# A change to a kernel

A Trainium2 kernel in raw Bass. Each change is traced through the code before it is run; then its result is given, and at the end why.

## The inputs

From the reference program:

~~~python
D_MODEL = 1024
BATCH = 1
SEQ = 256
DEPTH = 2
DEC_BATCH = 8
DEC_SEQ = 4
PAST_LEN = 256
PAGE_SIZE = 128
N_HEADS = 8
HEAD_DIM = D_MODEL // N_HEADS
IDX_HEADS = 8
IDX_DIM = 64
IDX_TOPK = 256
IDX_QBLOCK = 64
ATTN_SCALE = HEAD_DIM ** -0.5
ATTN_SPLITS = (N_HEADS * HEAD_DIM,
               2 * N_HEADS * HEAD_DIM,
               3 * N_HEADS * HEAD_DIM,
               3 * N_HEADS * HEAD_DIM + IDX_HEADS * IDX_DIM,
               3 * N_HEADS * HEAD_DIM + IDX_HEADS * IDX_DIM + IDX_DIM)
ATTN_IN = 3 * N_HEADS * HEAD_DIM + IDX_HEADS * IDX_DIM + IDX_DIM + IDX_HEADS
GM_CHUNK = 128
GM_WIDTH = D_MODEL
GM_GROUPS = 8
GM_GROUP_DIM = GM_WIDTH // GM_GROUPS
D_FF = 2816
N_EXPERTS = 8
TOP_K_EXPERTS = 2
D_FF_EXPERT = 3584
N_ATTN_LAYERS = (DEPTH + 1) // 2
N_GMLP_LAYERS = DEPTH // 2
EPS = 1e-6
NEG = -1e30
kernel_name = 'dsa_gmlp_hybrid_step'
~~~

The reference program's inputs, by name, type and shape:

~~~text
x_prompt: float32 [1, 256, 1024]
x_sample: float32 [8, 4, 1024]
cache_k: float32 [1, 20, 128, 8, 128]
cache_v: float32 [1, 20, 128, 8, 128]
cache_kidx: float32 [1, 20, 128, 64]
page_table: int32 [8, 2]
norm_mix: float32 [2, 1024]
norm_ffn: float32 [2, 1024]
attn_w_in: float32 [1, 1024, 3656]
attn_g_q: float32 [1, 128]
attn_g_k: float32 [1, 128]
attn_g_kidx: float32 [1, 64]
attn_w_out: float32 [1, 1024, 1024]
gm_w_in: float32 [1, 1024, 2048]
gm_ln_g: float32 [1, 1024]
gm_ln_b: float32 [1, 1024]
gm_w_s: float32 [1, 8, 128, 128]
gm_b_s: float32 [1, 8, 128]
gm_w_out: float32 [1, 1024, 1024]
ffn_w_gate: float32 [1, 1024, 2816]
ffn_w_up: float32 [1, 1024, 2816]
ffn_w_down: float32 [1, 2816, 1024]
moe_w_router: float32 [1, 1024, 8]
moe_w_gate: float32 [1, 8, 1024, 3584]
moe_w_up: float32 [1, 8, 1024, 3584]
moe_w_down: float32 [1, 8, 3584, 1024]
~~~

## The kernel

This version passes the check below. Parts that the changes do not touch are left out, as marked.

~~~python
import itertools
from contextlib import ExitStack
import concourse.bass as bass
from concourse import mybir
from concourse.alu_op_type import AluOpType as ALU
F32 = mybir.dt.float32
F32R = mybir.dt.float32r
I32 = mybir.dt.int32
ACT = mybir.ActivationFunctionType
AX = mybir.AxisListType
P = 128
D = 1024
# ... lines 13 to 15 left out
NS = NSEQ * TS
T = NP + NS
ROWS = [P, P, NS]
# ... lines 19 to 27 left out
CH = 512
NCH = DFE // CH
SLOT = KD * CH
RING = 7
EPS = 1e-6
NEG = -1e30
MARK = -3e38
# ... lines 35 to 38 left out
FAR = 1000.0
# ... lines 40 to 44 left out
HALF = SLOT // 2
# ... lines 46 to 50 left out
PER_ITEM = len(BODY)
HI = 2 * PER_ITEM
HPRO = 2 * len(PRO)
NH = 3
U0 = 2 * RING
# ... lines 56 to 62 left out
    def ap(self, name):
        return self.banks[self.index[name] % len(self.banks)]
# ... lines 65 to 77 left out
def build(nc, a, out):
# ... lines 79 to 81 left out
    def sb(name, shape, dt=F32, stack=None):
        return (stack or ctx).enter_context(nc.sbuf_tensor(name, shape, dt))
    def both(name, shape, stack=None):
        with ExitStack() as under:
            bits12 = sb(name + "_r", shape, F32R, stack=under)
        return sb(name, shape, stack=stack), bits12
    rings = [both(f"ring{i}", [P, SLOT]) for i in range(RING - 2)]
# ... lines 89 to 98 left out
    rings += [both(f"ring{i}", [P, SLOT]) for i in range(RING - 2, RING)]
    ring, ring_r = zip(*rings)
# ... lines 101 to 107 left out
    hT, hT_r = both("hT", [P, KD, T], trunk)
# ... lines 109 to 114 left out
    hE, hE_r = both("hE", [P, KD, T], under)
    under.close()
    tok = sb("tok", [P, 3, D], stack=early)
# ... lines 118 to 135 left out
    big, big_r = both("big", [P, 6 * CH], early)
# ... lines 137 to 146 left out
    so_sb = sb("so_sb", [P, 2, D], stack=under)
# ... lines 148 to 150 left out
    sb("vh_pad", [P, D // 4], stack=under)
    vh = sb("vh", [P, NV, D], F32R, stack=under)
# ... lines 153 to 168 left out
    hL, hL_r = both("hL", [P, KD, T], dense)
    ffn = ExitStack()
    hh = sb("hh", [P, NFB, T], F32R, stack=ffn)
    hhl, hhl_r = both("hhl", [P, NFB, T], ffn)
# ... lines 173 to 175 left out
    gv = sb("gv", [P, 3, D], stack=gm)
    gu = sb("gu", [P, KD, T], stack=gm)
    lng = sb("lng", [P, D], stack=gm)
    lnb = sb("lnb", [P, D], stack=gm)
# ... lines 180 to 187 left out
    dense.close()
    trunk.close()
    moe = ExitStack()
# ... lines 191 to 198 stand in the diff
    cnt_i = sb("cnt_i", [1, 1], I32, stack=moe)
    pick = sb("pick", [P, 3, P], F32R, stack=moe)
# ... lines 201 to 209 stand in the diff
    wk = sb("wk", [P, 3, 2 * E], stack=route)
    wr = sb("wr", [P, KD, E], stack=route)
    r8 = sb("r8", [P, 3, 8], stack=route)
    l8 = sb("l8", [P, 3, 8], stack=route)
    ex = sb("ex", [P, 3, E], stack=route)
    cden = sb("cden", [P, 3, 4], stack=route)
    pos = sb("pos", [P, 3, E], stack=route)
    cnt = sb("cnt", [P, 8], stack=route)
# ... lines 218 to 223 stand in the diff
    b_full, b_act, b_dve = sem("b_full"), sem("b_act"), sem("b_dve")
    A = Bank(banks[0:6], a_full, {"act": a_act, "dve": a_dve})
    B = Bank(banks[6:8], b_full, {"act": b_act, "dve": b_dve})
    w_in = [sem(f"w_in{i}") for i in range(RING)]
# ... lines 228 to 243 left out
    moe_zero, neg_m1, ex_ok, sel_ok, items_ok = (sem(n) for n in ("moe_zero", "neg_m1", "ex_ok", "sel_ok", "items_ok"))
    d_head, d_tail, p_tail, d_used = (sem(n) for n in ("d_head", "d_tail", "p_tail", "d_used"))
    h_head, h_tail, hh_head, hh_tail = (sem(n) for n in ("h_head", "h_tail", "hh_head", "hh_tail"))
    q_head, q_tail, q_used = sem("q_head"), sem("q_tail"), sem("q_used")
    t_full, pg_full, ga_full, sc_full = (sem(n) for n in ("t_full", "pg_full", "ga_full", "sc_full"))
    ro_full, xgr_ok = sem("ro_full"), sem("xgr_ok")
    heTh_ok, xgh_ok, hoh_ok, yh_ok = (sem(n) for n in ("heTh_ok", "xgh_ok", "hoh_ok", "yh_ok"))
    sg_ok, he_ok, heT_ok, xg_ok, pickT_ok, y_ok, pick_ok, sc_ok = (sem(n) for n in
        ("sg_ok", "he_ok", "heT_ok", "xg_ok", "pickT_ok", "y_ok", "pick_ok", "sc_ok"))
# ... lines 253 to 281 left out
    for half in range(2):
# ... lines 283 to 285 left out
        for half in range(2):
# ... lines 287 to 322 left out
    for half in range(2):
# ... lines 324 to 337 left out
        for half in range(2):
            A.add(("xo", m, half), "act")
    A.add("rt", "dve")
    for m in range(3):
        for half in range(2):
            A.add(("ho", m, half), "dve")
# ... lines 344 to 363 left out
        last = min(4 * i + 3, NFB - 1)
        stream += [(("fg", i), A.full(("fg", last))), (("fu", i), A.full(("fu", last)))]
    for half in range(2):
        for part in range(3):
# ... lines 368 to 373 left out
    slot, arrived_at, per_slot = {}, {}, [0] * RING
    for n, (name, _) in enumerate(stream):
        slot[name] = n % RING
        per_slot[n % RING] += 3 if name == "kiwi" else PAGES * 2 if name[0] in ("kp", "vp") else 1
        arrived_at[name] = (w_in[n % RING], 16 * per_slot[n % RING])
# ... lines 379 to 382 left out
    for half in range(2):
# ... lines 384 to 387 left out
    for half in range(2):
        for part in range(3):
            quarters += [(("fd", half, part), "rows", q) for q in range(min(8, NFB - 8 * part) // 2)]
    for half in range(2):
# ... lines 392 to 410 left out
    def value_page(n, ring=ring):
        return ring[slot["vp", n // 4]][:, D * (n % 4):D * (n % 4) + D]
    def value_heads(n):
        return vh[:, (n + 2) % NV, :]
    def of_pair(g, pg, e, part, bank=None):
# ... lines 416 to 420 left out
    def expert_slot(g):
        return (N0 + g) % RING
    def arrival(i, g):
        s = expert_slot(g)
# ... lines 425 to 430 stand in the diff
        return 2 * BODY.index((kind, c)) + h
    def after_half(i, p):
        return q_used, i * HI + (U0 + HPRO + p + 1)
    SCAT = {place(DOWN, 0) + 2 * k: k for k in range(6)}
    TURN_PICK = place(DOWN, 2)
    ROWS_OF = {place(GATE, 5): 0, place(UP, 5): 1}
# ... lines 437 to 443 stand in the diff
    assert PER_ITEM % RING == 0 and HI % NH == 0
    x_prompt, x_sample = a["x_prompt"][0], a["x_sample"].rearrange("b t d -> (b t) d")
    n_pool = a["cache_k"].shape[1]
# ... lines 447 to 461 left out
    def _(sp):
        sp.dma_start(pt_i[0:1, :], a["page_table"].rearrange("(o b) n -> o (b n)", o=1)).then_inc(pt_in, 16)
        for m in range(1, 3):
            src = x_prompt[P * m:P * m + P, :] if m < 2 else x_sample
            sp.dma_start(xin[0:ROWS[m], m, :], src).then_inc(x_in[m], 16)
        for n, (name, _) in enumerate(stream):
            if n >= RING:
                sp.wait_ge(*stream[n - RING][1])
            if n == 1:
                sp.wait_ge(par_in, 16 * 8)
            if n == 3:
                sp.wait_ge(pt_in, 16)
                for j in range(NSEQ * PAGES):
                    pg = sp.value_load(pt_i[0:1, j:j + 1], min_val=0, max_val=n_pool - 1)
                    sp.dma_start(kip[:, j, 0, :], a["cache_kidx"][0][bass.ds(pg, 1), :, :].rearrange("o s d -> (o s) d"))\
                      .then_inc(kip_in, 16)
            if n == RING - 2:
                sp.wait_ge(*A.full(("is", 5)))
                sp.wait_ge(*A.freed("wrep"))
                sp.wait_ge(*A.freed("isel"))
            s, got = n % RING, w_in[n % RING]
            if name == "qi":
                sp.dma_start(tile_cols(s, CH), cols(w_att, QI0, CH)).then_inc(got, 16)
            elif name == "kiwi":
                t = tile_cols(s, SMALLW)
                sp.dma_start(t[:, :, 0:ID], cols(w_att, KI0, ID)).then_inc(got, 16)
                sp.dma_start(t[:, :, ID:2 * ID], cols(w_att, KI0, ID)).then_inc(got, 16)
                sp.dma_start(t[:, :, 2 * ID:SMALLW], cols(w_att, WI0, IH)).then_inc(got, 16)
            elif name[0] in ("q", "k", "v"):
                c0 = {"q": Q0, "k": K0, "v": V0}[name[0]] + CH * name[1]
                sp.dma_start(tile_cols(s, CH), cols(w_att, c0, CH)).then_inc(got, 16)
            elif name[0] in ("kp", "vp"):
                for j in range(2 * PAGES):
                    pg = sp.value_load(pt_i[0:1, 4 * name[1] + j:4 * name[1] + j + 1], min_val=0, max_val=n_pool - 1)
                    src = cache[name[0]][bass.ds(pg, 1), :, :].rearrange("o s c -> (o s) c")
                    sp.dma_start(ring[s][:, D * j:D * j + D], src).then_inc(got, 16)
            elif name[0] == "wo":
                sp.dma_start(tile_cols(s, CH), cols(w_o, CH * name[1], CH)).then_inc(got, 16)
            elif name[0] in ("fg", "fu"):
                w = w_fg if name[0] == "fg" else w_fu
                width = min(CH, DFF - CH * name[1])
                sp.dma_start(tile_cols(s, width), cols(w, CH * name[1], width)).then_inc(got, 16)
            elif name[0] == "fd":
# ... lines 505 to 507 left out
                sp.dma_start(ring[s][:, 0:k * CH].rearrange("p (k f) -> p k f", k=k),
                             src.rearrange("(k p) f -> p k f", p=P)).then_inc(got, 16)
            elif name[0] in ("gv", "gu"):
                c0 = (D if name[0] == "gv" else 0) + CH * name[1]
                sp.dma_start(tile_cols(s, CH), cols(w_gi, c0, CH)).then_inc(got, 16)
            elif name[0] == "go":
                sp.dma_start(tile_cols(s, CH), cols(w_go, CH * name[1], CH)).then_inc(got, 16)
        def expert_tile(e, g, kind, c):
            s, got = expert_slot(g), w_in[expert_slot(g)]
            if kind != DOWN:
                w = a["moe_w_gate" if kind == GATE else "moe_w_up"][0]
                src = w[bass.ds(e, 1), :, CH * c:CH * c + CH].rearrange("o (k p) f -> p (o k) f", p=P)
                sp.dma_start(tile_cols(s, CH), src).then_inc(got, 16)
            else:
                chunks = a["moe_w_down"][0].rearrange("e (c f) d -> (e c) f d", c=NCH)
                sp.dma_start(ring[s][:].rearrange("p (k f) -> p k f", k=CH // P),
                             chunks[bass.ds(e * NCH + c, 1), :, :].rearrange("o (k p) f -> p (o k) f", p=P))\
                  .then_inc(got, 16)
        for g, (kind, c) in enumerate(PRO + BODY):
# ... lines 527 to 540 stand in the diff
        expert_body(last_item, LAST)
    @block.gpsimd
    def _(pool):
        done = [0]
        def link(ins):
            done[0] += 1
            ins.then_inc(pchain, 1)
            pool.wait_ge(pchain, done[0])
# ... lines 549 to 577 left out
        for part in range(2):
# ... lines 579 to 585 left out
        def tail_of(n):
            pool.wait_ge(d_head, n + 1)
            nc.gpsimd.tensor_tensor(in_tile(n, ring_r), in_tile(n), its_heads(n).bitcast(F32), ALU.subtract)\
# ... lines 589 to 596 left out
        select(sc1[:], ALU.is_ge, NEG, P, [[-1, NP]], 1).then_inc(masked, 1)
        pool.wait_ge(stored, 16 * 9)
        nc.gpsimd.memset(big_r[:, 2 * CH:6 * CH].bitcast(F32), 0.0).then_inc(stat_zero, 1)
        pool.wait_ge(*A.freed(("wst", 1)))
        select(wsT[:], ALU.is_ge, 0.0, 0, [[0, 8], [1, P]], -1).then_inc(ws_ok, 1)
# ... lines 602 to 607 stand in the diff
        nonlocal N_STORED
        done = [0]
        def link(ins):
            done[0] += 1
            ins.then_inc(achain, 1)
            act.wait_ge(achain, done[0])
        def copy(dst, src):
            return nc.scalar.activation(dst, src, ACT.Copy)
# ... lines 616 to 620 left out
        def heads_before(stop):
            while split[0] < stop:
# ... lines 623 to 627 left out
                copy(its_heads(n), in_tile(n)).then_inc(d_head, 1)
                split[0] += 1
        def h_heads(ready, seen, src=hL):
            for c in range(KD):
                act.wait_ge(ready, seen + c + 1)
                copy(hT_r[:, c, :], src[:, c, :]).then_inc(h_head, 1)
        start_counters(act, pickT_ok)
# ... lines 635 to 641 left out
        def squares_and_root(n, xt_ready):
# ... lines 643 to 645 left out
            nc.scalar.activation(rt[:], B.ap(("ssq", n))[:, 0:T], ACT.Sqrt, bias=epst[:, 0:1], scale=1.0 / D)\
# ... lines 647 to 652 left out
        def take_qi(p):
            act.wait_ge(*A.full(("qi", p)))
            bank = A.ap(("qi", p))
            for j in range(2):
                h, r = 2 * p + j, slice(ID * j, ID * j + ID)
                copy(qiz[r, h, :], bank[r, 0:T])
                last = copy(qix[r, :, h, :], bank[r, NP:T].rearrange("p (b t) -> p b t", t=TS))
# ... lines 660 to 662 left out
        nc.scalar.activation(rt[:], B.ap(("ssq", 0))[:, 0:T], ACT.Sqrt, bias=epst[:, 0:1], scale=1.0 / D)\
# ... lines 664 to 673 left out
        for q in range(4):
            act.wait_ge(*A.full(("kipt", q)))
            copy(kipT[:, 4 * q:4 * q + 4, :], A.ap(("kipt", q))[:].rearrange("p (a s) -> p a s", a=4)).then_inc(a_act, 1)
        def take_indexer(n):
            if n == 0:
                act.wait_ge(*A.full("kio"))
                kio = A.ap("kio")[:, 0:3 * P].rearrange("p (m d) -> p m d", m=3)
                copy(kitok[:, 0:2, :], kio[:, 0:2, 0:ID])
                copy(kitok[0:NS, 2, :], kio[0:NS, 2, 0:ID]).then_inc(a_act, 1)
# ... lines 683 to 691 left out
        for n in range(17):
# ... lines 693 to 706 left out
            if n == 9:
                act.wait_ge(*A.freed("kio"))
                for m in range(3):
                    store(rows_of(o_ki, m), kitok[0:ROWS[m], m, :])
        heads_before(F0)
        act.wait_ge(*A.full(("v", 2, 1)))
        for half in range(2):
            for m in range(3):
                r = ROWS[m]
                copy(tok[0:r, m, CH * half:CH * half + CH], A.ap(("v", m, half))[0:r, :]).then_inc(a_act, 1)
        act.wait_ge(*A.freed(("v", 2, 1)))
        for m in range(3):
            store(rows_of(o_v, m), tok[0:ROWS[m], m, :])
        for m in range(3):
            for half in range(2):
                act.wait_ge(*A.full(("kt", m, half)))
                r = ROWS[m]
                copy(ktok[0:r, m, CH * half:CH * half + CH], A.ap(("kt", m, half))[0:r, :]).then_inc(a_act, 1)
        act.wait_ge(*A.freed(("kt", 2, 1)))
        for m in range(3):
            store(rows_of(o_k, m), ktok[0:ROWS[m], m, :])
# ... lines 728 to 734 left out
        def take_kt(n):
# ... lines 736 to 738 left out
            copy(KT[:, n % 2, 0:4, :], A.ap(("ktr", n, 0))[:].rearrange("p (h s) -> p h s", h=4)).then_inc(a_act, 1)
        def value_head(n):
# ... lines 741 to 743 left out
            copy(value_heads(n), value_page(n)).then_inc(v_head, 1)
        def take_pair(i):
# ... lines 746 to 748 left out
            copy(so_sb[:, i % 2, 0:CH], A.ap(("ov", i, 0))[:]).then_inc(a_act, 1)
        take_kt(0)
        value_head(0)
        for b in range(NSEQ):
# ... lines 753 to 755 left out
            if 1 <= b <= NU:
# ... lines 757 to 760 left out
                copy(PT[:, u % 2, :], A.ap(("pt", u))[:]).then_inc(a_act, 1)
            if 2 * b + 2 < NPG:
                take_kt(2 * b + 2)
            if 2 <= b <= NU + 1:
# ... lines 765 to 768 left out
                copy(hT[:, hs[0]:hs[0] + nh, P * i:P * i + P],
# ... lines 770 to 772 left out
        copy(stS, B.ap("st")[:]).then_inc(b_act, 1)
        act.wait_ge(*B.full("stn"))
        copy(stN, B.ap("stn")[0:NS, 0:H * NS]).then_inc(b_act, 1)
# ... lines 776 to 780 left out
        for g in range(2):
            bank = A.ap(("spt", g))
            act.wait_ge(*A.full(("spt", g)))
            copy(own[:, P * g:P * g + P], bank[0:NS, 2 * P:3 * P])
            for pg in range(PAGES):
                for e in range(2):
                    last = copy(of_pair(g, pg, e, 0), of_pair(g, pg, e, 0, bank))
# ... lines 788 to 794 left out
        copy(hT[:, :, NP:T], B.ap("so")[:, 0:H * NS].rearrange("p (h q) -> p h q", h=H)).then_inc(b_act, 1)
        def hidden_head(f):
            act.wait_ge(*A.freed(("fu", f)))
            copy(hh[:, f, :], hhl[:, f, :]).then_inc(hh_head, 1)
# ... lines 799 to 815 left out
        act.dma_start(lng[:], a["gm_ln_g"][0:1, :].broadcast_to([P, D])).then_inc(gm_in, 16)
        act.dma_start(lnb[:], a["gm_ln_b"][0:1, :].broadcast_to([P, D])).then_inc(gm_in, 16)
# ... lines 818 to 821 left out
        for half in range(2):
            heads_before(GV0 + QU * half + QU + WD)
            for m in range(3):
                act.wait_ge(*A.full(("gv", m, half)))
                r = ROWS[m]
                nc.scalar.activation(gv[0:r, m, CH * half:CH * half + CH], A.ap(("gv", m, half))[0:r, :], ACT.Gelu)\
                  .then_inc(a_act, 1)
        for q in range(2):
            act.wait_ge(*A.full(("wst", q)))
            copy(wsT[:, 4 * q:4 * q + 4, :], A.ap(("wst", q))[:].rearrange("p (g i) -> p g i", g=4)).then_inc(a_act, 1)
# ... lines 832 to 846 left out
        for m in range(3):
            for half in range(2):
                act.wait_ge(*A.full(("xo", m, half)))
                r = ROWS[m]
                copy(xtok[0:r, m, CH * half:CH * half + CH], A.ap(("xo", m, half))[0:r, :]).then_inc(a_act, 1)
        for m in range(3):
            act.wait_ge(neg_m1, m + 1)
            nc.scalar.activation(ex[0:ROWS[m], m, :], lg[0:ROWS[m], m, 0:E], ACT.Exp,
                                 bias=cden[0:ROWS[m], m, 0:1]).then_inc(ex_ok, 1)
        for m in range(3):
# ... lines 857 to 863 stand in the diff
            copy(xgr[:, CH * half:CH * half + CH], bank[:]).then_inc(xgr_ok, 1)
        def take_gathered(bank, half):
            return copy(xgh[:, 4 * half:4 * half + 4, :], bank[:].rearrange("p (k s) -> p k s", k=4)).then_inc(xgh_ok, 1)
        def head(i, n):
            if n % 2 == 0:
                act.wait_ge(*arrival(i, n // 2))
            if n >= NH:
                act.wait_ge(q_used, i * HI + (U0 + n - NH + 1))
            copy(hi_buf(n), half_of(n // 2, n % 2)).then_inc(q_head, 1)
        def silu(i, c):
            nc.scalar.activation(he[:], banks[c % NCH % 2][:], ACT.Silu).then_inc(sg_ok, 1)
        def take_heT(i, c):
            act.wait_ge(t_full, i * NCH + (c + 1))
            copy(heTh[:], banks[6][:]).then_inc(heTh_ok, 1)
# ... lines 878 to 883 stand in the diff
            act.wait_ge(ga_full, half + 1)
            take_gathered(banks[6 + half], half)
        for n in range(NH, HPRO + 3):
            head(0, n)
            if n == HPRO:
                act.wait_ge(q_used, U0 + 2)
# ... lines 890 to 892 left out
        def act_body(i, tiles):
            halves = 2 * len(tiles)
            last = tiles is LAST
            for p in range(3, halves if last else halves + 3):
# ... lines 897 to 905 left out
                if p == TURN_PICK + 2:
                    act.wait_ge(pg_full, i + 1)
                    act.wait_ge(sc_full, i * 6 + 6)
                    copy(pickT[:, 0:T], banks[7][:, 0:T]).then_inc(pickT_ok, 1)
# ... lines 910 to 919 left out
            for half in range(2):
                copy(ysbh[:, CH * half:CH * half + CH], banks[4 + half][:]).then_inc(yh_ok, 1)
# ... lines 922 to 924 left out
        for m in range(3):
            act.wait_ge(sc_ok, last_item * 6 + (2 * m + 14))
            store(rows_of(o_y, m), xtok[0:ROWS[m], m, :])
        act.wait_ge(stored, 16 * N_STORED)
    @block.vector
    def _(dve):
        v = nc.vector
        done = [0]
        def link(ins):
            done[0] += 1
            ins.then_inc(chain, 1)
            dve.wait_ge(chain, done[0])
        split, turned = [VQ0], [KD]
        def tails_before(stop):
            while split[0] < stop:
                n = split[0]
                dve.wait_ge(d_head, n + 1)
                v.tensor_tensor(in_tile(n, ring_r), in_tile(n), its_heads(n).bitcast(F32), ALU.subtract)\
# ... lines 943 to 948 left out
        def norm(n, xt_ready, dst=None):
# ... lines 950 to 954 left out
            for c in range(KD):
                v.scalar_tensor_tensor(out=(hT if dst is None else dst)[:, c, :], in0=xT[:, c, :],
                                       scalar=gT[:, 8 * n + c:8 * n + c + 1],
                                       in1=rt[:], op0=ALU.mult, op1=ALU.mult).then_inc(h_ready, 1)
                if dst is hL and c >= 1:
# ... lines 960 to 966 stand in the diff
            dve.wait_ge(*A.full(("xt", c)))
            if c == 0:
                dve.wait_ge(*A.freed("par"))
            v.tensor_scalar(hE[:, c, :], A.ap(("xt", c))[:, 0:T], gT[:, c:c + 1], None, ALU.mult).then_inc(hg_ready, 1)
            v.tensor_copy(xT[:, c, :], A.ap(("xt", c))[:, 0:T]).then_inc(a_dve, 1)
# ... lines 972 to 980 left out
        def take_qi(p):
# ... lines 982 to 987 left out
            last.then_inc(a_dve, 1)
# ... lines 989 to 999 left out
        v.scalar_tensor_tensor(out=kiT[:], in0=A.ap("ki")[:, 0:T], scalar=gT[:, 34:35], in1=rt[:],
                               op0=ALU.mult, op1=ALU.mult).then_inc(a_dve, 1)
        dve.wait_ge(*A.full("wi"))
        v.tensor_scalar(wi[:], A.ap("wi")[:, 0:2 * IH].rearrange("p (m h) -> p m h", m=2), IH ** -0.5, None, ALU.mult)
        v.tensor_scalar(wiT[:], A.ap("wi")[0:IH, 64:64 + NS], IH ** -0.5, None, ALU.mult).then_inc(a_dve, 1)
# ... lines 1005 to 1010 left out
        v.tensor_tensor(selw[:, 1, :], selm[:, 1, :], A.ap("wrep")[:, 0:NS], ALU.mult).then_inc(a_dve, 1)
        def take_sample_scores():
            dve.wait_ge(*A.full("isel"))
            v.tensor_copy(scs[:], A.ap("isel")[0:NS, 0:WS]).then_inc(a_dve, 1)
# ... lines 1015 to 1038 left out
        def rounds():
            for r in range(TOPK_S // 8 + 1):
                last = r == TOPK_S // 8
                link(v.max(m8[0:NS, :], scs[:]))
                if last:
                    link(v.memset(m8[0:NS, 1:8], MARK))
                link(v.match_replace(scs[:], m8[0:NS, :], scs[:], MARK))
                yield
            dve.wait_ge(masked, 1)
            for scx in (sc0, sc1):
                for r in range(TOPK_P // 8):
                    link(v.max(m8[:], scx[:]))
                    link(v.match_replace(scx[:], m8[:], scx[:], MARK))
# ... lines 1052 to 1064 left out
        for n in range(16):
# ... lines 1066 to 1068 left out
            v.scalar_tensor_tensor(out=dst[:, n % 8, :], in0=A.ap(("qk", n))[:, 0:T], scalar=gT[:, g:g + 1],
                                   in1=rt2[:, n % 2, :], op0=ALU.mult, op1=ALU.mult).then_inc(a_dve, 1)
# ... lines 1071 to 1082 left out
        def softmax_in(u, rows, nh, w, bank, mask):
# ... lines 1084 to 1086 left out
            v.tensor_tensor(half, bank[0:rows, 0:nh * w].rearrange("p (h w) -> p h w", h=nh),
                            mask.unsqueeze(1).broadcast_to([rows, nh, w]), ALU.add).then_inc(a_dve, 1)
# ... lines 1089 to 1099 left out
        def take_kt(n):
# ... lines 1101 to 1103 left out
            v.tensor_copy(KT[:, n % 2, 4:8, :], A.ap(("ktr", n, 1))[:].rearrange("p (h s) -> p h s", h=4))\
             .then_inc(a_dve, 1)
# ... lines 1106 to 1109 left out
        def take_pair(i):
# ... lines 1111 to 1113 left out
            v.tensor_copy(so_sb[:, i % 2, CH:D], A.ap(("ov", i, 1))[:]).then_inc(a_dve, 1)
# ... lines 1115 to 1129 left out
        v.tensor_copy(maddr[:], A.ap("mrep")[:, 0:PAST + NS]).then_inc(a_dve, 1)
# ... lines 1131 to 1141 left out
        for g in range(2):
# ... lines 1143 to 1147 left out
            last.then_inc(a_dve, 1)
# ... lines 1149 to 1153 left out
        def residual(name, m):
            dve.wait_ge(*A.full((name, m)))
            v.tensor_tensor(xT[:, m, :], xT[:, m, :], A.ap((name, m))[:, 0:T], ALU.add).then_inc(a_dve, 1)
# ... lines 1157 to 1165 left out
        for f in range(NFB):
# ... lines 1167 to 1169 left out
            v.tensor_tensor(hhl[:, f, :], sg[:, f % 2, :], A.ap(("fu", f))[:, 0:T], ALU.mult).then_inc(a_dve, 1)
# ... lines 1171 to 1181 left out
        for m in range(3):
            if m:
                tails_before(GU0 + WD + m)
            r = ROWS[m]
# ... lines 1186 to 1192 left out
        v.tensor_copy(wst4[:], A.ap("wsr")[0:NS, 0:8 * TS].rearrange("p (g i) -> p g i", g=8)).then_inc(a_dve, 1)
# ... lines 1194 to 1203 left out
        for m in range(3):
            r = ROWS[m]
# ... lines 1206 to 1211 left out
        for g in range(8):
# ... lines 1213 to 1217 left out
            v.tensor_tensor(hL[:, g, NP:T].rearrange("p (b i) -> p b i", i=TS),
                            bank[:, NP:T].rearrange("p (b i) -> p b i", i=TS),
                            bsb[:, g, 0:TS].unsqueeze(1).broadcast_to([P, NSEQ, TS]), ALU.add).then_inc(a_dve, 1)
# ... lines 1221 to 1230 left out
        dve.wait_ge(moe_zero, 1)
        dve.wait_ge(*A.full("rt"))
        v.tensor_copy(lg[:, 0:2, 0:E], A.ap("rt")[:, 0:2 * E].rearrange("p (m e) -> p m e", m=2))
        v.tensor_copy(lg[0:NS, 2, 0:E], A.ap("rt")[0:NS, 2 * E:3 * E]).then_inc(a_dve, 1)
        dve.wait_ge(*A.freed("rt"))
        for m in range(3):
            r = ROWS[m]
            link(v.max(r8[0:r, m, :], lg[0:r, m, 0:E]))
            v.tensor_scalar(cden[0:r, m, 0:1], r8[0:r, m, 0:1], -1.0, None, ALU.mult).then_inc(neg_m1, 1)
            link(v.tensor_copy(l8[0:r, m, 0:2], r8[0:r, m, 0:2]))
            link(v.match_replace(wk[0:r, m, :], l8[0:r, m, :], lg[0:r, m, :], MARK))
# ... lines 1242 to 1244 left out
        def minus(dst, src, head):
            return v.tensor_tensor(dst, src, head.bitcast(F32), ALU.subtract)
        for m in range(3):
# ... lines 1248 to 1254 stand in the diff
            link(v.tensor_tensor(ex[0:r, m, :], ex[0:r, m, :], sel[0:r, m, :], ALU.mult))
            link(v.tensor_reduce(cden[0:r, m, 1:2], ex[0:r, m, :], AX.X, ALU.add))
            link(v.reciprocal(cden[0:r, m, 2:3], cden[0:r, m, 1:2]))
            for blk in range(MAXBLK):
                last = v.tensor_scalar(comb[0:r, m, 1 + E * blk:1 + E * blk + E], ex[0:r, m, :], cden[0:r, m, 2:3], None, ALU.mult)
# ... lines 1260 to 1263 left out
        v.tensor_copy(pos[0:NS, 2, :], A.ap("pos")[0:NS, 2 * E:3 * E]).then_inc(a_dve, 1)
        dve.wait_ge(*A.freed("pos"))
        for m in range(3):
            r = ROWS[m]
            link(v.scalar_tensor_tensor(out=pos[0:r, m, :], in0=pos[0:r, m, :], scalar=FAR, in1=sel[0:r, m, :],
                                        op0=ALU.add, op1=ALU.mult))
            for blk in range(MAXBLK):
                last = v.tensor_scalar(slot_of[0:r, m, E * blk:E * blk + E], pos[0:r, m, :], -FAR - P * blk, None, ALU.add)
            link(last)
        link(v.tensor_reduce(r8[0:1, 0, 0:1], cnt[0:1, 0:E], AX.X, ALU.max))
        link(v.tensor_scalar(r8[0:1, 0, 1:2], r8[0:1, 0, 0:1], float(P), float(E), ALU.is_gt, ALU.mult))
# ... lines 1275 to 1283 stand in the diff
        picks(0).then_inc(pick_ok, 1)
        dve.wait_ge(items_ok, 1)
        last_item = dve.value_load(cnt_i[0:1, 0:1], min_val=E - 1, max_val=ITEMS - 1)
        def add_back(i, k, bank):
            m, half = k // 2, k % 2
            dve.wait_ge(sc_full, i * 6 + (k + 1))
            x = xtok[0:ROWS[m], m, CH * half:CH * half + CH]
            v.scalar_tensor_tensor(out=x, in0=bank[0:ROWS[m], :], scalar=comb[0:ROWS[m], m, bass.ds(i, 1)],
# ... lines 1292 to 1298 stand in the diff
            minus(xgl[:, part, :], bank[:].rearrange("p (k s) -> p k s", k=4), xgh[:, part, :]).then_inc(xg_ok, 1)
        def hidden(i, c):
            dve.wait_ge(sg_ok, i * NCH + (c + 1))
            v.tensor_tensor(he[:], he[:], banks[2 + c % NCH % 2][:], ALU.mult).then_inc(he_ok, 1)
        def heT_tails(i, c):
            dve.wait_ge(heTh_ok, i * NCH + (c + 1))
            minus(heTl[:], banks[6][:], heTh[:]).then_inc(heT_ok, 1)
        tail(0, 0)
        for half in range(2):
            gathered_tails(banks[6 + half], half, half + 1)
        for n in range(1, HPRO + 3):
            tail(0, n)
        dve.wait_ge(q_used, U0 + HPRO)
        hidden(0, 0)
        def dve_body(i, tiles):
            halves = 2 * len(tiles)
# ... lines 1315 to 1331 left out
            for half in range(2):
                part = slice(CH * half, CH * half + CH)
                dve.wait_ge(yh_ok, i * 2 + (half + 1))
                minus(ysbl[:, part], banks[4 + half][:], ysbh[:, part]).then_inc(y_ok, 1)
# ... lines 1336 to 1342 left out
    def _(pe):
        mm = nc.tensor.matmul
# ... lines 1345 to 1347 left out
        def ssq(n):
# ... lines 1349 to 1351 left out
            for c in range(KD):
                last = mm(B.ap(("ssq", n))[:, 0:T], ones[:], hT[:, c, :], start=(c == 0), stop=(c == KD - 1))
            last.then_inc(b_full, 1)
        def project(group, tile, col, ready, rhs=hT, k=KD, width=P, ncols=T):
            A.room(pe, group)
            for c in range(k):
                if ready is not None:
                    pe.wait_ge(ready[0], ready[1] + c)
                last = mm(A.ap(group)[0:width, 0:ncols], tile[:, c, col:col + width], rhs[:, c, 0:ncols],
                          start=(c == 0), stop=(c == k - 1))
            last.then_inc(a_full, 1)
        def three(out, w_h, w_l, x_h, x_l, start, stop, weights_stay=True):
            def product(w, x, **flags):
                return mm(out, w, x, **flags) if weights_stay else mm(out, x, w, **flags)
            product(w_h, x_h, start=start, stop=False)
            read = product(w_h, x_l, start=False, stop=False)
            return read, product(w_l, x_h, start=False, stop=stop)
        def project_split(group, n, tails, ready=None):
            A.room(pe, group)
            pe.wait_ge(*its_tails_ready(n))
            w_h, w_l = its_heads(n), in_tile(n, ring_r)
            for c in range(KD):
                if ready is not None:
                    pe.wait_ge(h_tail, ready + c)
                read, last = three(A.ap(group)[:, 0:T], w_h[:, c, :], w_l[:, c, :], hT_r[:, c, :],
# ... lines 1377 to 1379 left out
        def to_tokens(group, src, m, half, ready):
            A.room(pe, group)
            pe.wait_ge(*ready)
            r = ROWS[m]
# ... lines 1384 to 1386 left out
        def project_tokens_split(name, half, n0, tails, seen=None):
            for m in range(3):
                A.room(pe, (name, m, half))
            for q in range(QU):
# ... lines 1391 to 1393 left out
                w_h, w_l = its_heads(n0 + q), in_tile(n0 + q, ring_r)
                for m in range(3):
                    tokens = slice(P * m, P * m + ROWS[m])
                    for j in range(2):
                        c = 2 * q + j
                        read, last = three(A.ap((name, m, half))[0:ROWS[m], :], w_h[:, j, :], w_l[:, j, :],
# ... lines 1400 to 1404 left out
        start_counters(pe, q_used)
# ... lines 1406 to 1410 left out
        for c in range(KD):
            A.room(pe, ("xt", c))
            for m in range(3):
                r = ROWS[m]
# ... lines 1415 to 1417 left out
        for p in range(4):
            project(("qi", p), w3("qi"), P * p, (hg_ready, 1) if p == 0 else None, hE)
            if p == 1:
                B.room(pe, ("ssq", 0))
                pe.wait_ge(sq_dve, 1)
                mm(B.ap(("ssq", 0))[:, 0:T], ones[:], hT[:, 0, :], start=True, stop=True).then_inc(b_full, 1)
# ... lines 1424 to 1427 left out
        for m in range(2):
            for c in range(KD):
                mm(A.ap("wi")[:, IH * m:IH * m + IH], hE[:, c, P * m:P * m + P], kw[:, c, 2 * ID:SMALLW],
                   start=(c == 0), stop=(c == KD - 1))
        for c in range(KD):
            last = mm(A.ap("wi")[0:IH, 64:64 + NS], kw[:, c, 2 * ID:SMALLW], hE[:, c, NP:T],
# ... lines 1434 to 1437 left out
        mm(B.ap("kissq")[:, 0:T], ident[:], kieps[:], start=True, stop=False)
        pe.wait_ge(kisq_ok, 1)
        mm(B.ap("kissq")[:, 0:T], ones[:], kisq[:], start=False, stop=True).then_inc(b_full, 1)
# ... lines 1441 to 1450 left out
        mm(A.ap("wrep")[:, 0:NS], rep8[:], wiT[:], start=True, stop=True).then_inc(a_full, 1)
# ... lines 1452 to 1490 left out
        def head_ssq(n):
            B.room(pe, ("qkn", n))
            pe.wait_ge(qsq, n + 1)
            mm(B.ap(("qkn", n))[:, 0:T], ones[:], sq2[:, n % 2, :], start=True, stop=True).then_inc(b_full, 1)
# ... lines 1495 to 1500 left out
        for half in range(2):
# ... lines 1502 to 1565 left out
        mm(A.ap("mrep")[:, 0:PAST + NS], rep32[:], madd_s[:], start=True, stop=True).then_inc(a_full, 1)
# ... lines 1567 to 1582 left out
        def values_of_pair(i):
# ... lines 1584 to 1586 left out
            for n in range(4 * i, 4 * i + 4):
                pe.wait_ge(v_tail, n + 1)
                left = stat[:, n % 2, n // 2, :]
                for half in range(2):
                    part = slice(CH * half, CH * half + CH)
                    read = mm(outs[half], left, value_heads(n)[:, part], start=(n == 4 * i), stop=False)
                read.then_inc(v_used, 1)
                for half in range(2):
                    part = slice(CH * half, CH * half + CH)
                    last = mm(outs[half], left, value_page(n, ring_r)[:, part], start=False, stop=(n == 4 * i + 3))
                    if n == 4 * i + 3:
                        last.then_inc(a_full, 1)
        def heads_of_pair(i):
            pe.wait_ge(*A.freed(("ov", i, 0)))
            pe.wait_ge(*A.freed(("ov", i, 1)))
            for h in range(H):
                c0 = NS * h + 2 * TS * i
                last = mm(so[:, c0:c0 + 2 * TS], so_sb[:, i % 2, P * h:P * h + P], pair_sel[:, h, :],
# ... lines 1605 to 1607 left out
        for h in range(H):
            mm(so[:, NS * h:NS * h + NS], tok[0:NS, 2, P * h:P * h + P], own[:, NS * h:NS * h + NS],
# ... lines 1610 to 1626 left out
        for half in range(2):
            for m in range(4):
                A.room(pe, ("fd", 4 * half + m))
            for part in range(3):
                for q in range(min(8, NFB - 8 * part) // 2):
                    pe.wait_ge(*its_tails_ready(n))
                    w_h, w_l = its_heads(n), in_tile(n, ring_r)
                    for j in range(2):
# ... lines 1635 to 1637 left out
                        for m in range(4):
                            cols_ = slice(P * m, P * m + P)
                            read, last = three(A.ap(("fd", 4 * half + m))[:, 0:T], w_h[:, j, cols_], w_l[:, j, cols_],
# ... lines 1641 to 1648 left out
        for half in range(2):
# ... lines 1650 to 1656 left out
        for c in range(KD):
            project_split(("gu", c), GU0 + c, hL_r)
            if c == 1:
                A.room(pe, "wsr")
                pe.wait_ge(ws_ok, 1)
                mm(A.ap("wsr")[0:NS, 0:8 * TS], rep4[:], wsT[0:TS, :, 0:TS], start=True, stop=True).then_inc(a_full, 1)
        pe.wait_ge(ln_ok, 4)
        pe.wait_ge(wsS_ok, 1)
        for g in range(8):
            A.room(pe, ("mix", g))
            for m in range(3):
                r = ROWS[m]
                mat = wsT[:, g, :] if m < 2 else wsS[:, g, :]
                last = mm(A.ap(("mix", g))[:, P * m:P * m + r], gv[0:r, m, P * g:P * g + P], mat, start=True, stop=True)
# ... lines 1671 to 1680 left out
        for m in range(3):
            r = ROWS[m]
            for c in range(KD):
                last = mm(A.ap("rt")[0:r, E * m:E * m + E], hT[:, c, P * m:P * m + r], wr[:, c, :],
                          start=(c == 0), stop=(c == KD - 1))
        last.then_inc(a_full, 1)
        for m in range(3):
            for half in range(2):
                to_tokens(("ho", m, half), hT, m, half, (h_ready, 4 * KD))
        A.room(pe, "pos")
        pe.wait_ge(sel_ok, 1)
        for m in range(4):
            r = ROWS[m] if m < 3 else P
            parts = list(range(min(m, 2) + 1)) if m < 3 else [0, 1, 2]
            for k in parts:
                kr = ROWS[k]
                left = upper[0:kr, 0:r] if k == m else ones[0:kr, 0:r]
                last = mm(A.ap("pos")[0:r, E * m:E * m + E], left, sel[0:kr, k, :], start=(k == 0), stop=(k == parts[-1]))
# ... lines 1699 to 1708 stand in the diff
            for j in range(4):
                c = 4 * half + j
                last = tr(bank[:, P * j:P * j + P], xgr[:, P * c:P * c + P], ident[:])
            last.then_inc(ga_full, 1)
        def scatter(k, bank):
            m, half = k // 2, k % 2
            part, left = slice(CH * half, CH * half + CH), pickT[:, P * m:P * m + P]
            mm(bank[:], left, ysbh[:, part], start=True, stop=False)
# ... lines 1717 to 1724 stand in the diff
                    k, part = 4 * h + j, slice(CH * j, CH * j + CH)
                    mm(bank, xgh[:, k, :], w_h[:, part], start=(k == 0), stop=False)
                    mm(bank, xgh[:, k, :], w_l[:, part], start=False, stop=False)
                    last = mm(bank, xgl[:, k, :], w_h[:, part], start=False, stop=(k == KD - 1))
            else:
                for j in range(2):
                    left = slice(P * (2 * h + j), P * (2 * h + j) + P)
                    first, final = c == 0 and h == 0 and j == 0, c == NCH - 1 and h == 1 and j == 1
                    for k in range(2):
                        part = slice(1024 * j + CH * k, 1024 * j + CH * k + CH)
                        bank = banks[4 + k][:]
                        mm(bank, heTh[:, left], w_h[:, part], start=first, stop=False)
                        mm(bank, heTh[:, left], w_l[:, part], start=False, stop=False)
                        last = mm(bank, heTl[:, left], w_h[:, part], start=False, stop=final)
            last.then_inc(q_used, 1)
# ... lines 1740 to 1744 left out
        pe.wait_ge(*A.freed(("ho", 2, 1)))
        pe.wait_ge(pick_ok, 1)
        pe.wait_ge(*B.freed(("ssq", 3)))
        for half in range(2):
            gather_rows(half, banks[6 + half])
        for half in range(2):
            turn_rows(half + 1, half, banks[6 + half])
        pe.wait_ge(moe_zero, 1)
# ... lines 1753 to 1758 left out
        def pe_body(i, tiles):
            last = tiles is LAST
            for p in range(2 * len(tiles)):
                kind, c = tiles[p // 2]
                if p % 2 == 0:
# ... lines 1764 to 1771 left out
                    if kind == DOWN:
                        pe.wait_ge(heT_ok, i * NCH + (c + 1))
                        if c == 0:
                            pe.wait_ge(y_ok, i * 2 + 2)
# ... lines 1776 to 1778 left out
                if p in SCAT:
                    k = SCAT[p]
                    if k == 0:
                        pe.wait_ge(pickT_ok, i + 1)
                    pe.wait_ge(sc_ok, i * 6 + (k + 6))
                    scatter(k, banks[7])
                if p == TURN_PICK:
                    pe.wait_ge(sc_ok, i * 6 + 12)
                    for m in range(3):
                        r = ROWS[m]
                        piece = tr(banks[7][:, P * m:P * m + r], pick[0:r, m, :].bitcast(F32), ident[0:r, 0:r])
                    piece.then_inc(pg_full, 1)
                if p in ROWS_OF and not last:
                    half = ROWS_OF[p]
                    if half == 0:
                        pe.wait_ge(pick_ok, i + 2)
                        pe.wait_ge(pickT_ok, i + 2)
# ... lines 1796 to 1804 left out
        pe.wait_ge(y_ok, last_item * 2 + 4)
        pe.wait_ge(pickT_ok, last_item + 2)
# ... lines 1807 to 1814 left out
OUTS = {
    "y_prompt": (1, NP, D), "y_sample": (NSEQ, TS, D),
    "k_prompt": (1, NP // P, P, H, HD), "v_prompt": (1, NP // P, P, H, HD), "kidx_prompt": (1, NP // P, P, ID),
    "k_sample": (1, NSEQ, TS, H, HD), "v_sample": (1, NSEQ, TS, H, HD), "kidx_sample": (1, NSEQ, TS, ID),
    "gm_v_sample": (1, NSEQ, TS, D),
}
def kernel(**inputs):
# ... lines 1822 to 1828 stand in the diff
        arrays[f"in_{name}"] = x
        ins[name] = nc.dram_tensor(f"in_{name}", x.shape, mybir.dt.from_np(x.dtype), kind="ExternalInput").ap()
    for name, shape in OUTS.items():
# ... lines 1832 to 1836 left out
~~~

## The check

Each version is built for the chip and then run in the instruction-level simulator with its race detector on. The run must end, and the outputs must be finite and agree with the reference within bounds. A version can fail by a data race, a semaphore race, a deadlock, NaN or inf, wrong values, a read of memory that it has not written, or a refusal by the build. The simulator fills memory that was never written with NaN and refuses most reads of bytes that still belong to an earlier tile. The race detector takes semaphore waits and drains, with what follows from them, as order. Queue order serves between TensorE's matmuls and transposes, except in the row-tile case below; on another engine it does not order a compute instruction's write after an earlier compute instruction's read, whatever the distance. It also counts as data races, when nothing orders them, two engines on one PSUM bank and 32-partition quadrant, reads included; two matmuls from different row tiles of one tiling mode into one bank and quadrant; and two Pool instructions in which different Q7 cores both read or both write the same 16 partitions, the cores being counted from each operand's start partition. A wait on an engine's compute instruction covers its earlier compute instructions. Most reads of SBUF or PSUM bytes last written under another tensor's name are refused, padding included.

## Change 1, to the kernel above

~~~diff
--- before.py
+++ after.py
@@ -191,8 +191,7 @@
     wqh = sb("wqh", [P, NH, HALF], F32R, stack=moe)
     assert NH * HALF >= 2 * KD * T + 1024
     xtok = sb("xtok", [P, 3, D], stack=moe)
-    htokh = sb("htokh", [P, 3, D], F32R, stack=moe)
-    htokl = sb("htokl", [P, 3, D], F32R, stack=moe)
+    htok = sb("htok", [P, 5, D], F32R, stack=moe)
     sel = sb("sel", [P, 3, E], stack=moe)
     slot_of = sb("slot_of", [P, 3, ITEMS + 1], stack=moe)
     comb = sb("comb", [P, 3, ITEMS + 1], stack=moe)
@@ -201,9 +200,8 @@
     pickT = sb("pickT", [P, 3 * P], F32R, stack=moe)
     xgh = sb("xgh", [P, KD, P], F32R, stack=moe)
     xgl = sb("xgl", [P, KD, P], F32R, stack=moe)
-    xgr = sb("xgr", [P, D], stack=moe)
     ysbh = sb("ysbh", [P, D], F32R, stack=moe)
-    ysbl = sb("ysbl", [P, D], F32R, stack=moe)
+    xgr, ysbl = both("ysbl", [P, D], moe)
     heTh = sb("heTh", [P, CH], F32R, stack=moe)
     route = ExitStack()
     lg = sb("lg", [P, 3, 2 * E], stack=route)
@@ -218,6 +216,7 @@
     route.close()
     heTl = sb("heTl", [P, CH], F32R, stack=moe)
     he = sb("he", [P, CH], stack=moe)
+    wql = sb("wql", [P, NH, HALF], F32R, stack=moe)
     moe.close()
     banks = [ctx.enter_context(nc.psum_tensor(f"bank{i}", [P, 512], F32)) for i in range(8)]
     a_full, a_act, a_dve = sem("a_full"), sem("a_act"), sem("a_dve")
@@ -425,6 +424,12 @@
         return w_in[s], i * (16 * PER_ITEM // RING) + 16 * (base_count[s] + g // RING + 1)
     def hi_buf(n):
         return wqh[:, n % NH, :]
+    def lo_buf(n):
+        return wql[:, n % NH, :]
+    def token_rows(m, low):
+        if m < 2:
+            return htok[:, 2 * low + m, :]
+        return htok[NS * low:NS * low + NS, 4, :]
     def half_of(g, h, ring=ring):
         return ring[expert_slot(g)][:, HALF * h:HALF * h + HALF]
     def place(kind, c, h=1):
@@ -437,7 +442,7 @@
     TAKE_ROWS = {place(DOWN, 4): 0, place(GATE, 6): 1}
     TURN_ROWS = {place(DOWN, 4): 0, place(GATE, 6): 1}
     TAKE = {place(DOWN, 5): 0, place(GATE, NCH, 0): 1}
-    BASE = {q_used: U0, pickT_ok: 1, y_ok: 2, sc_ok: 6}
+    BASE = {q_used: U0, q_tail: U0, pickT_ok: 1, y_ok: 2, sc_ok: 6}
     def start_counters(engine, *sems):
         for s in sems:
             engine.sem_inc(s, BASE[s])
@@ -527,14 +532,14 @@
             if g < RING:
                 sp.wait_ge(*stream[N0 + g - RING][1])
             else:
-                sp.wait_ge(q_used, U0 + 2 * (g - RING + 1))
+                sp.wait_ge(q_tail, U0 + 2 * (g - RING + 1))
             expert_tile(c // NCH, g, kind, c % NCH)
         sp.wait_ge(items_ok, 1)
         last_item = sp.value_load(cnt_i[0:1, 0:1], min_val=E - 1, max_val=ITEMS - 1)
         def expert_body(i, tiles):
             for t, (kind, c) in enumerate(tiles):
                 g = len(PRO) + t
-                sp.wait_ge(q_used, i * HI + (U0 + 2 * (g - RING + 1)))
+                sp.wait_ge(q_tail, i * HI + (U0 + 2 * (g - RING + 1)))
                 expert_tile((i + c // NCH) % E, g, kind, c % NCH)
         with sp.Fori(1, last_item) as i:
             expert_body(i, BODY)
@@ -602,6 +607,8 @@
         pool.wait_ge(*A.freed(("go", KD - 1)))
         for t, v in ((slot_of, -FAR), (comb, 0.0), (lg, MARK), (l8, MARK), (pickT, 0.0), (ysbh, 0.0), (ysbl, 0.0)):
             last = nc.gpsimd.memset(t[:] if t.dtype == F32 else t[:].bitcast(F32), v)
+        link(last)
+        last = nc.gpsimd.memset(htok[2 * NS:P, 4, :].bitcast(F32), 0.0)
         last.then_inc(moe_zero, 1)
     @block.scalar
     def _(act):
@@ -857,7 +864,7 @@
             for half in range(2):
                 act.wait_ge(*A.full(("ho", m, half)))
                 r = ROWS[m]
-                copy(htokh[0:r, m, CH * half:CH * half + CH], A.ap(("ho", m, half))[0:r, :]).then_inc(hoh_ok, 1)
+                copy(token_rows(m, 0)[:, CH * half:CH * half + CH], A.ap(("ho", m, half))[0:r, :]).then_inc(hoh_ok, 1)
         GA_BANK = [banks[7], banks[1]]
         def take_rows(n, bank, half):
             act.wait_ge(ro_full, n)
@@ -878,6 +885,7 @@
         act.wait_ge(*A.freed("pos"))
         for n in range(NH):
             head(0, n)
+        act.wait_ge(moe_zero, 1)
         for half in range(2):
             take_rows(half + 1, banks[6 + half], half)
         for half in range(2):
@@ -960,7 +968,7 @@
                     h_tail_of(c - 1)
             if dst is hL:
                 h_tail_of(KD - 1)
-        start_counters(dve, sc_ok, y_ok)
+        start_counters(dve, sc_ok, y_ok, q_tail)
         dve.wait_ge(*A.full("par"))
         v.tensor_copy(gT[:], A.ap("par")[:, 0:35]).then_inc(a_dve, 1)
         for c in range(KD):
@@ -1248,7 +1256,7 @@
             for half in range(2):
                 r, part = ROWS[m], slice(CH * half, CH * half + CH)
                 dve.wait_ge(hoh_ok, 2 * m + half + 1)
-                minus(htokl[0:r, m, part], A.ap(("ho", m, half))[0:r, :], htokh[0:r, m, part]).then_inc(a_dve, 1)
+                minus(token_rows(m, 1)[:, part], A.ap(("ho", m, half))[0:r, :], token_rows(m, 0)[:, part]).then_inc(a_dve, 1)
         dve.wait_ge(ex_ok, 3)
         for m in range(3):
             r = ROWS[m]
@@ -1275,9 +1283,10 @@
         link(v.tensor_scalar(r8[0:1, 0, 2:3], r8[0:1, 0, 0:1], float(2 * P), float(E), ALU.is_gt, ALU.mult))
         link(v.tensor_tensor(r8[0:1, 0, 3:4], r8[0:1, 0, 1:2], r8[0:1, 0, 2:3], ALU.add))
         v.tensor_scalar(cnt_i[0:1, 0:1], r8[0:1, 0, 3:4], float(E - 1), None, ALU.add).then_inc(items_ok, 1)
+        link(v.tensor_copy(slot_of[NS:2 * NS, 2, :], slot_of[0:NS, 2, :]))
         def picks(item):
             for m in range(3):
-                r = ROWS[m]
+                r = P
                 last = v.tensor_scalar(pick[0:r, m, :], iota[0:r, :], slot_of[0:r, m, bass.ds(item, 1)], None,
                                        ALU.is_equal)
             return last
@@ -1292,7 +1301,7 @@
                                    in1=x, op0=ALU.mult, op1=ALU.add).then_inc(sc_ok, 1)
         def tail(i, n):
             dve.wait_ge(q_head, i * HI + (n + 1))
-            minus(half_of(n // 2, n % 2, ring_r), half_of(n // 2, n % 2), hi_buf(n)).then_inc(q_tail, 1)
+            minus(lo_buf(n), half_of(n // 2, n % 2), hi_buf(n)).then_inc(q_tail, 1)
         def gathered_tails(bank, half, n):
             dve.wait_ge(xgh_ok, n)
             part = slice(4 * half, 4 * half + 4)
@@ -1699,10 +1708,10 @@
         last.then_inc(a_full, 1)
         def gather_rows(half, bank):
             part = slice(CH * half, CH * half + CH)
-            for m in range(3):
-                r = ROWS[m]
-                mm(bank[:], pick[0:r, m, :], htokh[0:r, m, part], start=(m == 0), stop=False)
-                last = mm(bank[:], pick[0:r, m, :], htokl[0:r, m, part], start=False, stop=(m == 2))
+            for m in range(2):
+                for low in range(2):
+                    mm(bank[:], pick[:, m, :], token_rows(m, low)[:, part], start=(m == 0 and low == 0), stop=False)
+            last = mm(bank[:], pick[:, 2, :], htok[:, 4, part], start=False, stop=True)
             last.then_inc(ro_full, 1)
         def turn_rows(n, half, bank):
             pe.wait_ge(xgr_ok, n)
@@ -1717,8 +1726,8 @@
             mm(bank[:], left, ysbl[:, part], start=False, stop=True).then_inc(sc_full, 1)
         def half_tile(i, n, kind, c):
             h = n % 2
-            pe.wait_ge(q_tail, i * HI + (n + 1))
-            w_h, w_l = hi_buf(n), half_of(n // 2, h, ring_r)
+            pe.wait_ge(q_tail, i * HI + (U0 + n + 1))
+            w_h, w_l = hi_buf(n), lo_buf(n)
             if kind != DOWN:
                 bank = banks[2 * kind + c % NCH % 2][:]
                 for j in range(4):
@@ -1822,7 +1831,8 @@
     import numpy as np
     import concourse.bacc as bacc
     from concourse.bass_utils import run_bass_kernel_spmd
-    nc = bacc.Bacc("TRN2", target_bir_lowering=False, num_devices=1)
+    nc = bacc.Bacc("TRN2", target_bir_lowering=False, num_devices=1,
+                   dynamic_dma_scratch_size=1024)
     arrays, ins, outs = {}, {}, {}
     for name in INS:
         x = np.ascontiguousarray(inputs[name])
~~~

### Trace

1. The diff, hunk by hunk.
   - htokh and htokl, [P,3,D] each, become one F32R htok [P,5,D].
   - xgr and ysbl become `xgr, ysbl = both("ysbl", [P, D], moe)`.
   - wql [P,NH,HALF] is placed after he.
   - lo_buf and token_rows are new.
   - BASE gains q_tail: U0, and dve starts that counter.
   - The expert DMAs on sp wait on q_tail instead of q_used.
   - pool links its memsets and adds one of `htok[2 * NS:P, 4, :]`.
   - act copies into token_rows(m, 0) and waits moe_zero before take_rows; dve writes token_rows(m, 1).
   - slot_of rows 0:NS, plane 2, are copied to NS:2*NS, and picks cover P rows.
   - tail writes lo_buf; gather_rows and half_tile read the new layout.
   - The DMA scratch becomes 1024 bytes.

2. Space. htok is 20 KiB against 24, and xgr shares ysbl's 4 KiB. wql is 3*2048*4 = 24 KiB, placed after he. The scratch drops from 16 KiB to 1 KiB. The total cannot be formed because many allocations are left out. The growth of 24 is met by 8 + 15, all but 1 KiB. The scratch serves software descriptor generation, and the printed DMAs are issued from sp and act, which are hardware queues in the Trainium skill's DMA page. No refusal shows.

3. htok. NS is 32 (8*4). For m=2, low=1, the slice is htok[32:64, 4, :]. The minus has `A.ap(("ho", m, half))[0:r, :]` in PSUM and htok[0:32,4] in SBUF: one PSUM input and one SBUF input, so the two-SBUF quadrant hazard does not arise. Rows 64:128 come from the pool memset, all under htok's name. The PE reads `htok[:, 4, part]` after pick_ok. dve incremented pick_ok after waiting moe_zero, hoh_ok and its own a_dve writes (`dve.wait_ge(*A.freed("pos"))` is past those). The rows are complete and ordered.

4. Does the extra memset overwrite live dense data? By the assert, wqh covers 2*KD*T + 1024 words. Plane 4 then lands on the end of the old gv and on gu, near the old lng or lnb, inside the former htokl range. pool waits `A.freed(("go", KD - 1))`, after the layer norm's reads and those of gu. That closes it as far as printed lines go.

5. picks over P rows. For m=2, slot_of rows 0:32 are computed, rows 32:64 are copied, and rows 64:128 hold -FAR from the memset. iota never equals -FAR, so pick is 0 there. The copy reads after `link(last)` and is itself linked. Rows 32:64 of pick duplicate the samples, giving high plus low in one product over 128 rows. start is set at m=0, low=0 and stop on the fifth matmul. TURN_PICK uses only `pick[0:r, m, :]`, so scatter gets no duplicates. The values are right.

6. wql reuse. tail(i,n) waits `q_head` n+1. head n≥3 waited q_used U0+n-2, i.e. half n-3 done by PE. With n=3, buffer 0 waits U0+1, half 0. With n=4, buffer 1 waits U0+2. Across items HI % NH == 0 keeps the slots aligned. The write after read is ordered through act.

7. Ring reuse on sp. For g=7 the wait is q_tail ≥ 14+2, which is tails 0 and 1 of tile 0; each tail waited its head, so both readers of the ring are finished. PE no longer reads the ring here. At item i the wait is i*HI + U0 + 2*(g-6), consistent with PE's `i * HI + (U0 + n + 1)`. dve alone increments q_tail, base included, so no count is ambiguous.

8. heTl over route, with wql past it. tail(0,0) writes wql after the router work. The r8, pos and cnt reads on dve end in links or `dve.wait_ge(items_ok, 1)`; wr was read by PE before "rt" became full, and ex's uses on dve end in a link. This closes on the visible lines; some lines are left out.

9. xgr and ysbl. both() opens ysbl_r in F32R, frees it and allocates ysbl at the same place, so xgr is the tensor named "ysbl" and ysbl is "ysbl_r", same bytes. Are their lifetimes disjoint in a steady item? SCAT runs at place(DOWN,0)+0..10, and TURN_PICK at place(DOWN,2) waits `sc_ok, i * 6 + 12`, after all six. TAKE_ROWS starts at place(DOWN,4), later. The y tails write ysbl at the item's end, after turn_rows. In the steady state every scatter reads bytes that minus wrote under ysbl_r. That much holds, assuming BODY's order, which is left out, puts DOWN 4 later.

10. And item 0? Its scatters belong to no earlier item. They are served by start values: `BASE` gives pickT_ok 1, y_ok 2 and sc_ok 6, and pool memsets pickT, ysbh and ysbl to 0.0. In order:
   - pool writes ysbl_r with zeros and increments moe_zero.
   - act waits moe_zero, then take_rows(1, banks[6], 0) and take_rows(2, banks[7], 1) execute `copy(xgr[:, CH * half:CH * half + CH], bank[:])`, overwriting all 1024 columns on 128 partitions under the name "ysbl".
   - turn_rows reads xgr, legally.
   - pe_body(0), p = place(DOWN, 0), k=0: pickT_ok ≥ 1 and sc_ok ≥ 6 are met by the bases, and scatter(0, banks[7]) issues `mm(bank[:], left, ysbl[:, part], start=False, stop=True)`.

11. Who last wrote ysbl[:, 0:512] under "ysbl_r" before that read? Only the memset, and it has been overwritten under "ysbl". The first minus into ysbl comes at the end of dve_body(0), waiting yh_ok 3 or less from banks 4 and 5, whose accumulation only starts at DOWN 0. No changed line zeroes ysbl again, and the old code needed no second zeroing since xgr was separate. Numerically pickT is zero and the gathered rows are finite, so the product would be zero; the values would survive. The check, however, refuses this read of bytes last written under another tensor's name.

12. Could the order be different, with the memset after take_rows? The new `act.wait_ge(moe_zero, 1)` rules that out. Is there a race? PE waited xgr_ok in turn_rows, so the read is ordered after the overwrite; it is a stale-name read on every schedule.

13. Weighing. The token layout, wql, the ring waits and the counters all close. The fault met first is the first scatter of item 0 reading ysbl_r after xgr overwrote its zeros. It is certain on every schedule. The remaining doubts are the space total and hidden lines. The forecast is a refused read of another tensor's bytes.

Verdict before the run: it reads memory that it has not written, or goes out of bounds (chance of passing: 14 in 100).

### Result

The version read memory that it had not written, or went out of bounds.

~~~text
RuntimeError: Attempt to read data for sbuf tensor ysbl_r (id: 106) accessed memory that's potentially conflicting with
  - ysbl (line 83, 
~~~

## Trying a fix

Step 11 found this fault. The message, cut off after `ysbl` (line 83), names `ysbl_r` (id 106), the tensor `scatter` reads. A repair must write zeros under `ysbl_r` after the prologue's `turn_rows` reads and before item 0's first `scatter`; the vector engine passes between both.

~~~diff
--- before.py
+++ after.py
@@ -1316,4 +1316,5 @@
         for half in range(2):
             gathered_tails(banks[6 + half], half, half + 1)
+        v.memset(ysbl[:].bitcast(F32), 0.0)
         for n in range(1, HPRO + 3):
             tail(0, n)
~~~

The second `gathered_tails` waits `xgh_ok` 2, which follows `ga_full` 2, so both readers of `xgr` are done before the memset. The next `tail(0, 1)` raises `q_tail`, and PE waits for it long before the first scatter, so the zeros are ordered too. No count or allocation changes. What remains is a second fault hidden by the first, most likely a race of `htok` or `wql` with earlier tenants in left-out lines. Chance of passing: 82 in 100.

The patched version passed the check.

The run confirms that the named fault is gone and that no second one shows; the patched version was not run on a chip. It cures the fault by a real write. "A repair must write zeros" is too strong: a separate `xgr` would also remove this read, if its 4 KiB fit, which the printed lines do not show. The calls of `half_tile` before the first scatter are left out, so "long before" rests on unseen lines. Pool's own memset of `ysbl` is now redundant and could be dropped.

## Why change 1 failed

The deciding rule is the check's: most reads of SBUF bytes last written under another tensor's name are refused, and this matmul's read of `ysbl` is one of them. It holds even where the other factor, here pickT, is all zeros. Before the change `xgr` had bytes of its own, so Pool's zeros in `ysbl` stayed until item 0's scatters had read them.

On a chip (not run), item 0 multiplies finite rows by a pickT of zeros, so the code indicates that only the checker objects.

The trace in hindsight. The forecast was right. Steps 10 and 11 decided it. Step 11's "waiting yh_ok 3 or less" is loose: for item 0 the waits are `i * 2 + (half + 1)`, which gives 1 and 2. The conclusion is unaffected. Step 9 rested on the left-out order of BODY, step 2 on unseen allocations, step 8 on left-out lines, and step 4's place "near the old lng or lnb" was a guess. The patched version keeps the token layout, wql, the q_tail waits, the smaller scratch and the shared bytes of xgr and ysbl, and passes, which settles those doubts for the check only.

To carry over. When two tensors are put on the same bytes and one relied on an initial fill, check the first iteration: the other tensor's startup write may destroy the fill before a read that the counters' starting values let through.
